# A change to a kernel

A Trainium2 kernel in Tile for eight cores. Each change is traced through the code before it is run; then its result is given, and at the end why.

## The inputs

From the reference program:

~~~python
D_MODEL = 1024
BATCH = 1
SEQ = 1024
DEPTH = 1
CONV_WIDTH = D_MODEL // 4
CONV_KSIZE = 31
ML_HEADS = 4
ML_HEAD_DIM = D_MODEL // 16
ML_WIDTH = ML_HEADS * ML_HEAD_DIM
ML_QK_CONV = 4
ML_CHUNK = 128
DA_HEADS = 4
DA_QK_DIM = D_MODEL // 16
DA_V_DIM = 2 * DA_QK_DIM
DA_WIDTH = DA_HEADS * DA_V_DIM
Q_BLOCK = 128
D_FF = 4 * D_MODEL
SPLIT_SIZES = (CONV_WIDTH, CONV_WIDTH,
               2 * ML_WIDTH, ML_WIDTH, ML_WIDTH,
               ML_HEADS, ML_HEADS,
               DA_HEADS * 2 * DA_QK_DIM, DA_HEADS * 2 * DA_QK_DIM, DA_WIDTH)
SPLIT_POINTS = tuple(int(p) for p in np.cumsum(SPLIT_SIZES)[:-1])
D_IN_PROJ = sum(SPLIT_SIZES)
DEEPNORM_ALPHA = (2 * DEPTH) ** 0.25
DEEPNORM_BETA = (8 * DEPTH) ** -0.25
LN_EPS = 1e-5
kernel_name = 'hymba_conv_mlstm_diffattn_deepnorm'
_first_inputs = setup_float32
_narrow_inputs = setup_float32
~~~

The reference program's inputs, by name, type and shape, before any split over the cores:

~~~text
x: bfloat16 [1, 1024, 1024]
w_in: bfloat16 [1, 1024, 3080]
b_igate: bfloat16 [1, 4]
b_fgate: bfloat16 [1, 4]
conv_dw_w: bfloat16 [1, 31, 256]
conv_dw_b: bfloat16 [1, 256]
conv_ln_g: bfloat16 [1, 256]
conv_ln_b: bfloat16 [1, 256]
conv_pw_w: bfloat16 [1, 256, 256]
conv_pw_b: bfloat16 [1, 256]
ml_conv_w: bfloat16 [1, 4, 512]
ml_conv_b: bfloat16 [1, 512]
ml_norm_g: bfloat16 [1, 256]
lam_q1: bfloat16 [1, 64]
lam_k1: bfloat16 [1, 64]
lam_q2: bfloat16 [1, 64]
lam_k2: bfloat16 [1, 64]
da_norm_g: bfloat16 [1, 128]
w_out: bfloat16 [1, 1024, 1024]
ln1_g: bfloat16 [1, 1024]
ln1_b: bfloat16 [1, 1024]
w_up: bfloat16 [1, 1024, 4096]
w_down: bfloat16 [1, 4096, 1024]
ln2_g: bfloat16 [1, 1024]
ln2_b: bfloat16 [1, 1024]
~~~

## The kernel

This version passes the check below. Parts that the changes do not touch are left out, as marked.

~~~python
from contextlib import ExitStack
import numpy as np
import ml_dtypes
import concourse.bass as bass
import concourse.tile as tile
from concourse import mybir
from concourse.libnrt import (
    PhysicalAddress,
    get_dma_mask_from_physical,
    logical_to_physical_core_id,
)
BF = mybir.dt.bfloat16
F32 = mybir.dt.float32
ALU = mybir.AluOpType
ACT = mybir.ActivationFunctionType
AX = mybir.AxisListType
ALPHA = 2.0 ** 0.25
EPS = 1e-5
LAM_INIT = 0.2
NEG = -1e30
KVW = 1024
def input_shard_spec():
    return {"w_up": (None, None, "hbm"), "w_down": (None, "hbm", None)}
def _phys(arm):
    base = arm.logical - arm.logical % 8
    return [
        logical_to_physical_core_id(base + r, arm.node_id_4, trn_type="TRN2")
        for r in range(8)
    ]
def _engines(src, dsts, most=16):
    legal = [[e for e in range(16) if get_dma_mask_from_physical(src, d) >> e & 1] for d in dsts]
    masks = [0] * len(dsts)
    counts = [0] * len(dsts)
    taken = set()
    want = [most] * len(dsts)
    progress = True
    while progress:
        progress = False
        order = sorted(range(len(dsts)), key=lambda i: (counts[i], len(legal[i])))
        for i in order:
            if counts[i] >= want[i]:
                continue
            free = [e for e in legal[i] if e not in taken]
            if not free:
                continue
            scarce = [e for e in free if sum(e in l for l in legal) == 1]
            e = (scarce or free)[0]
            taken.add(e)
            masks[i] |= 1 << e
            counts[i] += 1
            progress = True
            break
    return masks, counts
def _send(cc, arm, items, sem, local=None):
    phys = _phys(arm)
    me = arm.pa.phys
    masks, counts = _engines(me, [phys[r] for r, _, _ in items])
    tr = []
    for (r, dst, src), m in zip(items, masks):
        pa = PhysicalAddress.from_phys(phys[r])
        tr.append(
            bass.RemoteDMATransfer(
                dma_engine_mask=m,
                srcs=[src],
                dsts=[bass.Dst(dst, rid=pa.rid, pnc=pa.pnc, write_sem=sem.sem)],
            )
        )
    cc.remote_dma_fused(tr, local_sem=local)
    return counts
def _incoming(arm, senders):
    phys = _phys(arm)
    me = arm.logical % 8
    total = 0
    for r in range(8):
        t = senders(r)
        if me in t:
            _, counts = _engines(phys[r], [phys[x] for x in t])
            total += sum(c for c, x in zip(counts, t) if x == me)
    return total
def _chunk(r):
    p, b = r // 2, r % 2
    return 2 * p + (b ^ (p & 1))
# ... lines 83 to 115 left out
def kernel(tc, ins, outs):
    nc = tc.nc
    out = outs[0]
    V, S, G, T = nc.vector, nc.scalar, nc.gpsimd, nc.tensor
# ... lines 120 to 129 left out
    def after(dma, inst):
        tc.add_manual_dep(
            dma.ins,
            inst.ins.name,
            mybir.DependencyInfo(mybir.DependencyClass.Sync, mybir.DependencyReason.DATA),
            reason="load order",
        )
    with (
        tc.tile_pool(name="w", bufs=1) as wp,
        tc.tile_pool(name="act", bufs=1) as ap,
        tc.tile_pool(name="wk", bufs=2) as wk,
# ... lines 141 to 143 left out
    ):
        early = ExitStack()
        cur = [early.enter_context(tc.tile_pool(name="early", bufs=1, reuse_waits="tile"))]
        def big(name):
            return psA.tile([128, 1024], F32, name=name, tag="big")
        def mm(shape, name, dt=F32, tag="mm"):
            return psB.tile(shape, dt, name=name, tag=tag)
        def ac(shape, name, dt=F32):
            return mm(shape, name, dt, "ac")
        def sb(shape, name, dt=BF):
            return cur[0].tile(shape, dt, name=name)
        def keep(shape, name, dt=BF):
            return ap.tile(shape, dt, name=name)
        zer = keep([128, 512], "zer")
        V.memset(zer[:], 0.0)
        def wpool():
            return big("wps") if cold[0] else ac([128, 512], "wps")
        cold = [True]
        def warm(n):
            wps = wpool()
            for _ in range(n):
                T.matmul(wps[:, 0:512], zer[:, 0:128], zer[:], start=True, stop=True)
        warm(9)
        cb = wp.tile([128, 512], BF, name="cb_t")
        cf = wp.tile([128, 129], F32, name="cf_t")
        c4 = wp.tile([4, 644], F32, name="c4_t")
        pc = wp.tile([128, 66], F32, name="pc_t")
# ... lines 171 to 174 left out
        def row0(j):
            return (2 * j + par_b) * 128 if j % 2 == 0 else (2 * j + 1 - par_b) * 128
        def wcols(off, width):
            return w_in[:, bass.ds(off, width) if not isinstance(off, int) else slice(off, off + width)].rearrange(
                "(k p) c -> p k c", p=128
            )
        def head_cols(lo, n, width):
            v = w_in[:, lo : lo + n * 4 * width].rearrange("(k p) (g h c) -> p k g h c", p=128, g=n, h=4)
            return v[:, :, :, bass.ds(hd, 1), :].rearrange("p k g h c -> p k g (h c)")
# ... lines 184 to 239 left out
        G.dma_start(out=prm[0:31, :], in_=dw[:, 0:128])
        G.dma_start(out=prm[31:62, :], in_=dw[:, 128:256])
        G.dma_start(out=bi[:, 0:1], in_=ins["b_igate"][0:1, bass.ds(hd, 1)].broadcast_to([4, 1]))
        G.dma_start(out=bi[:, 1:2], in_=ins["b_fgate"][0:1, bass.ds(hd, 1)].broadcast_to([4, 1]))
        nc.sync.dma_start(out=prm2[0:1, :], in_=ins["da_norm_g"][:, :])
        nc.sync.dma_start(out=prm2[1:2, 0:64], in_=ins["ml_norm_g"][:, bass.ds(hd * 64, 64)])
        for r0, n in ((5, "conv_ln_g"), (7, "conv_ln_b"), (9, "conv_pw_b")):
            nc.sync.dma_start(out=prm2[r0 : r0 + 2, :], in_=ins[n][0].rearrange("(k p) -> k p", p=128))
        for r0, n in ((13, "ln1_g"), (21, "ln1_b")):
            nc.sync.dma_start(out=prm2[r0 : r0 + 8, :], in_=ins[n][0].rearrange("(k p) -> k p", p=128))
        nc.sync.dma_start(out=dwb[:], in_=ins["conv_dw_b"][:, :])
        ident = cb[:, 0:128]
        maskT = cb[:, 128:256]
        maskQ = cb[:, 256:384]
# ... lines 254 to 257 left out
        kv = sb([128, KVW], "kv")
        rkv = keep([128, KVW], "rkv")
        tst = sb([64, 4, 65], "tst", F32)
        rts = keep([64, 8, 65], "rts", F32)
        stt = sb([128, 4, 2], "stt", F32)
        rst = keep([128, 8, 2], "rst", F32)
        yml = sb([64, 4, 128], "yml")
        ryml = keep([128, 2, 128], "ryml")
        yda = sb([128, 4, 128], "yda")
        ryda = keep([128, 4, 128], "ryda")
        rx1 = keep([128, 8, 128], "rx1")
        rpar = keep([128, 1024], "rpar")
        cuts = ((0, 256), (256, 512), (512, 1024))
        gath = [[keep([128, 4, c1 - c0], f"gath{d}{h}") for h, (c0, c1) in enumerate(cuts)] for d in range(2)]
        for d in range(2):
            for h in range(3):
                V.memset(gath[d][h][:], 0.0)
        nhalf = keep([128, 4], "nhalf", F32)
        G.memset(nhalf[:], -0.5)
        epst = keep([128, 1], "epst", F32)
        G.memset(epst[:], EPS)
        with tc.collective(
            replica_groups=[list(range(8))],
            sems=14,
            shared_outs=[rkv[:], rts[:], rst[:], ryml[:], ryda[:], rx1[:], rpar[:]] + [t[:] for g in gath for t in g],
        ) as cc:
            def exchange(slot, items_of, senders, acquire, ns=None):
                for arm in tc.SwitchCoreId([mybir.EngineType.Pool], n=256):
                    me = arm.logical % 8
                    _send(cc, arm, items_of(me), cc.sems[slot])
                    n = _incoming(arm, senders)
                    cc.wait_inc(cc.sems[slot], n, acquire=acquire, expected_ns=ns)
            def quad(r):
                return [2 * q + r % 2 for q in range(4)]
            def partner(r):
                return [r ^ 1]
            wo = wp.tile([128, 8, 1024], BF, name="wo")
            wu = wp.tile([128, 8, 2048], BF, name="wu")
            wo = wp.tile([128, 8, 1024], BF, name="wo")
            wu = wp.tile([128, 8, 2048], BF, name="wu")
            mixer = ExitStack()
# ... lines 299 to 308 left out
            qT = sb([128, 2, 4, 128], "qT")
            pr = keep([128, 96], "pr", F32)
            dwh = sb([128, 62], "dwh", F32)
            mdiag = sb([128, 4, 128], "mdiag")
            diag = sb([128, 62, 128], "diag")
            idl = sb([128, 2, 128], "idl", F32)
            xc = keep([128, 1024], "xc")
            ida = keep([128, 2, 128], "ida")
            idr = sb([128, 128], "idr", F32)
# ... lines 318 to 327 left out
            def vdiag(n):
                for j in [next(dnext) for _ in range(n)]:
                    V.tensor_scalar(diag[:, j, :], ident, dwh[:, j : j + 1], None, ALU.mult)
            def sdiag(n):
                for j in [next(dnext) for _ in range(n)]:
                    S.activation(diag[:, j, :], ident, ACT.Copy, scale=dwh[:, j : j + 1])
            def gdiag(n):
                for j in [(next(dnext), next(dnext))[0] for _ in range(n)]:
                    G.tensor_tensor(
                        diag[:, j : j + 2, :],
                        ident.unsqueeze(1).broadcast_to([128, 2, 128]),
                        dwh[:, j : j + 2].unsqueeze(2).broadcast_to([128, 2, 128]),
                        ALU.mult,
                    )
            def kproj(c):
                for k in range(8):
                    T.matmul(kp[:, 128 * c : 128 * c + 128], wdk[:, k, :], xT[:, k, c, 32:160], start=k == 0, stop=k == 7)
# ... lines 345 to 360 left out
            prh = sb([128, 12], "prh", F32)
# ... lines 362 to 413 left out
            def mproj(hf):
                mp = ac([128, 2, 131], f"mp{hf}")
                for k in range(8):
                    T.matmul(mp[:], wmqk[:, k, :], xT[:, k, 2 * hf : 2 * hf + 2, 29:160], start=k == 0, stop=k == 7)
                V.tensor_copy(ms[:, 2 * hf : 2 * hf + 2, :], mp[:])
# ... lines 419 to 443 left out
            def qproj(lo, hi):
                for k in range(lo, hi):
                    T.matmul(qp[:, 0:512], wdq[:, k, :], xT[:, k, :, 32:160], start=k == 0, stop=k == 7)
# ... lines 447 to 460 left out
            V.tensor_copy(stt[:], stk[:, 0:8].rearrange("p (c q) -> p c q", q=2))
            exchange(
                10,
                lambda me: [(t, rst[:, 2 * c + ((me % 2) ^ (c & 1)), :], stt[:, c, :]) for t in (me, me ^ 1) for c in range(4)],
                lambda r: [t for t in (r, r ^ 1) for c in range(4)],
                [rst[:]],
# ... lines 467 to 470 left out
            pe = sb([128, 4], "pe", F32)
            V.tensor_tensor(pe[:], tok[:, 0, :], stt[:, :, 1], ALU.subtract)
            S.activation(pe[:], pe[:], ACT.Exp)
            S.mul(qT[64:128, 1].rearrange("p a b -> p (a b)"), qp[64:128, 0:512], 0.125)
# ... lines 475 to 477 left out
            G.tensor_copy(n3[0:4, :], ncm[:])
            G.tensor_tensor(ncm[:], ncm[:], n3[0:4, :], ALU.subtract)
            G.tensor_copy(cmm[:], ncm[:])
            G.tensor_copy(n3[32:36, :], cmm[:])
            G.tensor_tensor(n3[64:68, :], ncm[:], cmm[:], ALU.subtract)
            gdiag(1)
            oss = sb([128, 4], "oss", F32)
            ob = sb([128, 4, 128], "ob")
            att = {}
            def load_wu(i, inst):
                d = nc.sync.dma_start(
                    out=wu[:, :, 256 * i : 256 * i + 256],
                    in_=ins["w_up"][0, :, 256 * i : 256 * i + 256].rearrange("(k p) c -> p k c", p=128),
                )
                after(d, inst)
            def scores(j, mps=(0, 1)):
                w = 128 * (j + 1)
                if 0 in mps:
                    att[j] = {
                        "nm": wk.tile([128, 2], F32, name="nm"),
                        "ls": wk.tile([128, 2], F32, name="lsm"),
# ... lines 499 to 501 left out
                A = att[j]
                for mp in mps:
                    if j >= 2:
                        s1 = big("s1")
                        v = s1[:].rearrange("p (o k) -> p o k", o=2)[:, :, 0:w]
                    else:
                        if mp == 0:
                            A["s"] = big("s1")
# ... lines 510 to 514 left out
            def rowmax(j, mp=None):
                w, A = 128 * (j + 1), att[j]
                if mp is None:
                    V.tensor_reduce(
                        A["nm"][:], A["s"][:].rearrange("p (m k) -> p m k", m=2)[:, :, 0 : 2 * w], AX.X, ALU.max, negate=True
                    )
                else:
                    V.tensor_reduce(A["nm"][:, mp : mp + 1], A["v"][mp], AX.XY, ALU.max, negate=True)
            def expo(j, mp):
                A = att[j]
                S.activation(A["P"][:, mp], A["v"][mp], ACT.Exp, bias=A["nm"][:, mp : mp + 1], accum_out=A["ls"][:, mp : mp + 1])
            def norm(j):
                A = att[j]
                A["dg"] = wk.tile([128, 2, 128], BF, name="dg")
                rl = wk.tile([128, 2], F32, name="rl")
                V.reciprocal(rl[:], A["ls"][:])
                G.tensor_tensor(A["dg"][:], idl[:], rl[:].unsqueeze(2).broadcast_to([128, 2, 128]), ALU.mult)
            def tpose(j):
                A = att[j]
                dg = A["dg"]
                nb = 2 * (j + 1)
                Pb = A["P"][:].rearrange("p m o (b t) -> p m (o b) t", t=128)
                wT = sb([128, nb, 128], f"wT{j}")
                for h0 in range(0, nb, 4):
                    nn = min(4, nb - h0)
                    tt = mm([128, nn, 128], "tt")
                    for i in range(nn):
                        for mp in range(2):
                            T.matmul(tt[:, i, :], Pb[:, mp, h0 + i, :], dg[:, mp, :], start=mp == 0, stop=mp == 1)
                    S.copy(wT[:, h0 : h0 + nn, :], tt[:])
                A["wT"] = wT
            def pvmul(j):
                wT = att[j]["wT"]
                nb = 2 * (j + 1)
                for i in range(nb):
                    vt = kv if i <= j else rkv
                    c = i if i <= j else i - j - 1
                    T.matmul(oall[:, j, :], wT[:, i, :], vt[:, 512 + 128 * c : 640 + 128 * c], start=i == 0, stop=i == nb - 1)
            def osq(j):
                jk = wk.tile([128, 128], F32, name="jk")
                S.activation(jk[:], oall[:, j, :], ACT.Square, accum_out=oss[:, j : j + 1])
            def opow(j):
                js = slice(j, j + 2)
                V.tensor_scalar(oss[:, js], oss[:, js], 1.0 / 128, EPS, ALU.mult, ALU.add)
                G.tensor_tensor(oss[:, js], oss[:, js], nhalf[:, 0:2], ALU.pow)
            def oscale(j):
                js = slice(j, j + 2)
                V.tensor_tensor(ob[:, js], oall[:, js], oss[:, js].unsqueeze(2).broadcast_to([128, 2, 128]), ALU.mult)
            def oflip(j):
                js = slice(j, j + 2)
                obp = mm([128, 2, 128], "obp", BF)
                for q in range(2):
                    T.transpose(obp[:, q, :], ob[:, j + q, :], ident)
                V.tensor_scalar(yda[:, js, :], obp[:], gda[:, 0:1], None, ALU.mult)
            def taps(a, b):
                for i in range(a, b):
                    ct, t = i // 31, i % 31
                    o = cv[:, 128 * ct : 128 * ct + 128]
                    if t == 0:
                        T.matmul(o, ones_r, dwb[:, 128 * ct : 128 * ct + 128], start=True, stop=False)
                    T.matmul(o, yc[:, ct, 2 + t : 130 + t], diag[:, i, :], start=False, stop=t == 30)
            ktp = mm([128, 4, 64], "ktp", BF)
            for c in range(4):
                T.transpose(ktp[:, c, :], mkk[:, 128 * c : 128 * c + 128], ident[0:64, 0:64])
            ktok = sb([128, 4, 64], "ktok")
            V.tensor_copy(ktok[:], ktp[:])
            pv = sb([128, 4, 65], "pv")
            V.tensor_tensor(pv[:], mva[:], pe[:].unsqueeze(2).broadcast_to([128, 4, 65]), ALU.mult)
            yc = sb([128, 2, 160], "yc")
            def conv_in(ct, mid=None):
                cga = mm([128, 2, 160], f"cga{ct}")
                for q, w0 in ((0, 256), (1, 0)):
                    if q and mid is not None:
                        mid()
                    for k in range(8):
                        T.matmul(cga[:, q, :], wcga[:, k, w0 + 128 * ct : w0 + 128 * ct + 128], xcT[:, k, :], start=k == 0, stop=k == 7)
                return cga
            def conv_act(ct, cga):
                tg = wk.tile([128, 160], F32, name="tg")
                S.activation(tg[:], cga[:, 0, :], ACT.Tanh, scale=0.5)
                V.scalar_tensor_tensor(yc[:, ct, :], tg[:], 1.0, cga[:, 1, :], ALU.add, ALU.mult)
            cl = None
            def first_scores():
                scores(3, (0,))
                nonlocal cl
                cl = mm([64, 4, 65], "cl")
                for c in range(4):
                    T.matmul(cl[:, c, :], ktok[:, c, :], pv[:, c, :], start=True, stop=True)
                scores(3, (1,))
# ... lines 604 to 625 left out
            gda = sb([128, 1], "gda", F32)
# ... lines 627 to 637 left out
            sx = sb([128, 4, 8], "sx", F32)
            V.tensor_tensor(sx[:], gm.unsqueeze(1).broadcast_to([128, 4, 8]), vm, ALU.mult)
            zz = sb([128, 8], "zz", F32)
            V.tensor_tensor(zz[:], rst[:, :, 1], se[:], ALU.subtract)
            mpv = sb([128, 4], "mpv", F32)
            V.tensor_reduce(mpv[:], sx[:], AX.X, ALU.add)
            V.tensor_tensor(zz[:], zz[:], gm, ALU.add)
            zm = sb([128, 4, 8], "zm", F32)
            V.tensor_tensor(zm[:], zz[:].unsqueeze(1).broadcast_to([128, 4, 8]), nv, ALU.add)
            Z = sb([128, 4], "Z", F32)
            V.tensor_reduce(Z[:], zm[:], AX.X, ALU.max)
            V.tensor_scalar(Z[:], Z[:], 0.0, None, ALU.max)
            V.tensor_tensor(zm[:], zm[:], Z[:].unsqueeze(2).broadcast_to([128, 4, 8]), ALU.subtract)
            norm(3)
            gdiag(2)
# ... lines 653 to 655 left out
            for i in range(2):
                d = nc.sync.dma_start(
                    out=wo[:, 4 * i : 4 * i + 4, :],
                    in_=ins["w_out"][0, 512 * i : 512 * i + 512, :].rearrange("(k p) c -> p k c", p=128),
                )
                after(d, wse)
            for i in range(2):
                load_wu(i, wse)
            V.tensor_tensor(mpv[:], mpv[:], Z[:], ALU.add)
            conv_act(1, cga1)
            em = sb([128, 4, 128], "em")
            for c in range(4):
                S.activation(em[:, c, :], ep[:, c, :], ACT.Exp, bias=tok[:, 0, c : c + 1])
            qkp = ac([128, 4, 128], "qkp")
            for c in range(4):
                cs = slice(128 * c, 128 * c + 128)
                T.matmul(qkp[:, c, :], mkk[:, cs], mq[:, cs], start=True, stop=True)
            scores(2)
            tms = []
            for c in (3, 2, 1, 0):
                n = 2 * c + 1
                tm = sb([64, n, 65], f"tm{c}")
                G.tensor_tensor(
                    tm[:], rts[:, 0:n, :], ws[0:64, c, 0:n].unsqueeze(2).broadcast_to([64, n, 65]), ALU.mult
                )
                tms.append((c, tm))
            ex3 = sb([128, 3, 4], "ex3", F32)
            Mj = sb([128, 4], "Mj", F32)
            V.tensor_tensor(Mj[:], tok[:, 2, :], mpv[:], ALU.max)
            V.tensor_tensor(ex3[:, 0], tok[:, 2, :], Mj[:], ALU.subtract)
            V.tensor_tensor(ex3[:, 1], mpv[:], Mj[:], ALU.subtract)
            V.scalar_tensor_tensor(ex3[:, 2], Mj[:], -1.0, tok[:, 1, :], ALU.mult, ALU.subtract)
# ... lines 688 to 732 left out
            taps(10, 31)
            V.tensor_tensor(hm[:], hm[:], dn[:].unsqueeze(2).broadcast_to([128, 4, 64]), ALU.mult)
            hst = sb([128, 4, 6], "hst", F32)
            hmv = sb([128, 4, 2], "hmv", F32)
            for u in range(4):
                V.bn_stats(hst[:, u, :], hm[:, u, :])
            norm(0)
            for u in range(4):
                V.bn_aggr(hmv[:, u, :], hst[:, u, :])
            hrs = sb([128, 4], "hrs", F32)
            V.tensor_scalar(hrs[:], hmv[:, :, 1], EPS, None, ALU.add)
            G.tensor_tensor(hrs[:], hrs[:], nhalf[:], ALU.pow)
            pvmul(2)
            osq(2)
            tpose(1)
            taps(31, 40)
            tpose(0)
            taps(40, 62)
            pvmul(1)
            opow(2)
            hnb = sb([128, 4], "hnb", F32)
            V.scalar_tensor_tensor(hnb[:], hmv[:, :, 0], -1.0, hrs[:], ALU.mult, ALU.mult)
            hb_ = sb([128, 4, 64], "hb_")
            for u in range(4):
                if u % 2:
                    S.activation(hb_[:, u, :], hm[:, u, :], ACT.Identity, bias=hnb[:, u : u + 1], scale=hrs[:, u : u + 1])
                else:
                    V.tensor_scalar(hb_[:, u, :], hm[:, u, :], hmv[:, u, 0:1], hrs[:, u : u + 1], ALU.subtract, ALU.mult)
            cst = sb([128, 6], "cst", F32)
            cmv = sb([128, 2], "cmv", F32)
            V.bn_stats(cst[:], cv[:])
            V.bn_aggr(cmv[:], cst[:])
            crs = sb([128, 1], "crs", F32)
            V.tensor_scalar(crs[:], cmv[:, 1:2], EPS, None, ALU.add)
            G.tensor_tensor(crs[:], crs[:], nhalf[:, 0:1], ALU.pow)
            osq(1)
            hbp = mm([64, 4, 128], "hbp", BF)
            for c in range(4):
                T.transpose(hbp[:, c, :], hb_[:, c, :], ident)
            pvmul(0)
            osq(0)
            V.tensor_scalar(yml[:], hbp[:], pr[0:64, 68:69], None, ALU.mult)
            exchange(
                2,
                lambda me: [
                    (t, ryml[64 * (me // 2 % 2) : 64 * (me // 2 % 2) + 64, me // 4, :], yml[:, t // 2, :]) for t in quad(me)
                ],
                quad,
                [ryml[:]],
                3000,
            )
            oscale(2)
            opow(0)
            cn = sb([128, 256], "cn")
            V.tensor_scalar(cn[:], cv[:], cmv[:, 0:1], crs[:, 0:1], ALU.subtract, ALU.mult)
            oflip(2)
            cnp = mm([128, 2, 128], "cnp", BF)
            for ct in range(2):
                T.transpose(cnp[:, ct, :], cn[:, 128 * ct : 128 * ct + 128], ident)
            oscale(0)
            oflip(0)
            exchange(
                3,
                lambda me: [(t, ryda[:, me // 2, :], yda[:, t // 2, :]) for t in quad(me)],
                quad,
                [ryda[:]],
                3000,
            )
            pos = [big(f"op{n}")[:, 0:512] for n in range(2)]
            def oproj(n, lhs, start, stop):
                for i, (l, r) in enumerate(lhs):
                    m = T.matmul(
                        pos[n], l, r[:, 512 * n : 512 * n + 512], start=start and i == 0, stop=stop and i == len(lhs) - 1
                    )
                return m
            for n in range(2):
                oproj(n, [(ida[:, t, :], xc) for t in range(2)], True, False)
            cold[0] = False
            warm(1)
            cs_ = sb([128, 2, 128], "cs_")
            for ct in range(2):
                t2 = wk.tile([128, 128], F32, name="t2")
                S.activation(t2[:], cnp[:, ct, :], ACT.Tanh, bias=prh[:, 8 + ct : 9 + ct], scale=prh[:, 6 + ct : 7 + ct])
                z2 = wk.tile([128, 128], F32, name="z2")
                S.activation(z2[:], cnp[:, ct, :], ACT.Identity, bias=pr[:, 74 + ct : 75 + ct], scale=pr[:, 72 + ct : 73 + ct])
                V.scalar_tensor_tensor(cs_[:, ct, :], t2[:], 1.0, z2[:], ALU.add, ALU.mult)
            ycT = sb([128, 2, 128], "ycT")
            for ot in range(2):
                pwp = mm([128, 128], f"pwp{ot}")
                for ct in range(2):
                    T.matmul(pwp[:], pww[:, ct, 128 * ot : 128 * ot + 128], cs_[:, ct, :], start=ct == 0, stop=ct == 1)
                if ot:
                    V.tensor_scalar(ycT[:, ot, :], pwp[:], 0.5, pr[:, 76 + ot : 77 + ot], ALU.mult, ALU.add)
                else:
                    S.activation(ycT[:, ot, :], pwp[:], ACT.Identity, bias=pr[:, 76 + ot : 77 + ot], scale=0.5)
            dum2 = keep([128, 1], "dum2", F32)
            S.activation(dum2[:], epst[:], ACT.Abs_reciprocal_sqrt, bias=epst[:, 0:1])
            for n in range(2):
                oproj(n, [(ryml[:, i, :], wo[:, 2 + i, :]) for i in range(2)], False, False)
            warm(2)
            tail = [(ycT[:, i, :], wo[:, i, :]) for i in range(2)] + [(ryda[:, i, :], wo[:, 4 + i, :]) for i in range(4)]
            for n in range(2):
                m = oproj(n, tail, False, True)
                if n == 0:
                    for i in range(2, 8):
                        load_wu(i, m)
            early.close()
            cur[0] = stack.enter_context(tc.tile_pool(name="late", bufs=1, reuse_waits="tile"))
            lnb = {n: sb([128, 1024], f"b_{n}") for n in ("ln1_g", "ln1_b", "ln2_g", "ln2_b")}
            wd = sb([128, 16, 1024], "wd")
            pre = [sb([128, 512], f"pre{n}", F32) for n in range(2)]
            x1T = sb([128, 8, 128], "x1T")
            par = sb([128, 1024], "par")
            def load_wd(i, inst):
                d = nc.sync.dma_start(
                    out=wd[:, 2 * i : 2 * i + 2, :],
                    in_=ins["w_down"][0, 256 * i : 256 * i + 256, :].rearrange("(k p) c -> p k c", p=128),
                )
                after(d, inst)
            def layer_norm(stat, name):
                mv = sb([128, 2], f"mv{name}", F32)
                V.bn_aggr(mv[:], stat[:])
                rs = sb([128, 1], f"rs{name}", F32)
                S.activation(rs[:], mv[:, 1:2], ACT.Abs_reciprocal_sqrt, bias=epst[:, 0:1])
                return mv, rs
            st1 = sb([128, 2, 6], "st1", F32)
            for n in range(2):
                i1 = V.bn_stats(st1[:, n, :], pos[n])
                if n == 0:
                    for nm in ("ln1_g", "ln1_b"):
                        d = nc.sync.dma_start(out=lnb[nm][:], in_=ins[nm][0:1, :].broadcast_to([128, 1024]))
                        after(d, i1)
            mv1, rs1 = layer_norm(st1, "1")
            xn1 = [sb([128, 512], f"xn1{n}") for n in range(2)]
            nb1 = sb([128, 1], "nb1", F32)
            V.scalar_tensor_tensor(nb1[:], mv1[:, 0:1], -1.0, rs1[:], ALU.mult, ALU.mult)
            warm(8)
            for n in range(2):
                if n:
                    S.activation(xn1[n][:], pos[n], ACT.Identity, bias=nb1[:, 0:1], scale=rs1[:, 0:1])
                else:
                    V.tensor_scalar(xn1[n][:], pos[n], mv1[:, 0:1], rs1[:, 0:1], ALU.subtract, ALU.mult)
            for k0, k1 in ((0, 5), (5, 8)):
                xtp = ac([128, k1 - k0, 128], "xtp", BF)
                for k in range(k0, k1):
                    T.transpose(xtp[:, k - k0, :], xn1[k // 4][:, 128 * (k % 4) : 128 * (k % 4) + 128], ident)
                for k in range(k0, k1):
                    if k0:
                        S.activation(
                            x1T[:, k, :], xtp[:, k - k0, :], ACT.Identity, bias=pr[:, 88 + k : 89 + k], scale=pr[:, 80 + k : 81 + k]
                        )
                    else:
                        V.tensor_scalar(
                            x1T[:, k, :], xtp[:, k - k0, :], pr[:, 80 + k : 81 + k], pr[:, 88 + k : 89 + k], ALU.mult, ALU.add
                        )
            exchange(4, lambda me: [(me ^ 1, rx1[:], x1T[:])], partner, [rx1[:]], 3000)
            ax = [sb([128, 512], f"ax{n}", F32) for n in range(2)]
            for n in range(2):
                ns = slice(512 * n, 512 * n + 512)
                G.tensor_tensor(ax[n][:], xn1[n][:], lnb["ln1_g"][:, ns], ALU.mult)
                G.tensor_tensor(ax[n][:], ax[n][:], lnb["ln1_b"][:, ns], ALU.add)
            hT = {}
            for nm, src in (("own", x1T), ("oth", rx1)):
                hT[nm] = [sb([128, 4, 128], f"h_{nm}{g}") for g in range(4)]
                for g in range(4):
                    up = mm([128, 4, 128], "up")
                    for j in range(4):
                        f = 4 * g + j
                        for k in range(8):
                            T.matmul(up[:, j, :], wu[:, k, 128 * f : 128 * f + 128], src[:, k, :], start=k == 0, stop=k == 7)
                    rl = wk.tile([128, 4, 128], BF, name="rl")
                    i1 = S.activation(rl[:], up[:], ACT.Relu)
                    V.tensor_tensor(hT[nm][g][:], rl[:], rl[:], ALU.mult)
                    if nm == "own":
                        load_wd(2 * g, i1)
                        load_wd(2 * g + 1, i1)
                    if nm == "own" and g == 3:
                        for n2 in ("ln2_g", "ln2_b"):
                            d = nc.sync.dma_start(out=lnb[n2][:], in_=ins[n2][0:1, :].broadcast_to([128, 1024]))
                            after(d, i1)
            def down(h, n, name):
                d = mm([128, 512], name)
                for f in range(16):
                    T.matmul(d[:], h[f // 4][:, f % 4, :], wd[:, f, 512 * n : 512 * n + 512], start=f == 0, stop=f == 15)
                return d
            for n in range(2):
                do = down(hT["oth"], n, "do")
                (S.copy if n else V.tensor_copy)(par[:, 512 * n : 512 * n + 512], do[:])
            exchange(5, lambda me: [(me ^ 1, rpar[:], par[:])], partner, [rpar[:]], 3000)
            st2 = sb([128, 4, 6], "st2", F32)
            for n in range(2):
                ns = slice(512 * n, 512 * n + 512)
                V.scalar_tensor_tensor(ax[n][:], ax[n][:], ALPHA, rpar[:, ns], ALU.mult, ALU.add)
            for g, (c0, c1) in enumerate(((0, 512), (512, 768), (768, 896), (896, 1024))):
                n, o = c0 // 512, c0 % 512
                cs = slice(o, o + c1 - c0)
                dm = mm([128, c1 - c0], "dm")
                for f in range(16):
                    T.matmul(dm[:], hT["own"][f // 4][:, f % 4, :], wd[:, f, c0:c1], start=f == 0, stop=f == 15)
                V.tensor_tensor(pre[n][:, cs], dm[:], ax[n][:, cs], ALU.add)
                V.bn_stats(st2[:, g, :], pre[n][:, cs])
            mv2, rs2 = layer_norm(st2, "2")
            o_d = out.rearrange("b (d r p) c -> p d (b r) c", p=128, d=2)
            yo = [sb([128, c1 - c0], f"yo{h}") for h, (c0, c1) in enumerate(cuts)]
            for h, (c0, c1) in enumerate(cuts):
                n, cs = c0 // 512, slice(c0 % 512, c0 % 512 + c1 - c0)
                V.scalar_tensor_tensor(
                    ax[n][:, cs], pre[n][:, cs], mv2[:, 0:1], lnb["ln2_g"][:, c0:c1], ALU.subtract, ALU.mult
                )
                V.scalar_tensor_tensor(
                    yo[h][:], ax[n][:, cs], rs2[:, 0:1], lnb["ln2_b"][:, c0:c1], ALU.mult, ALU.add
                )
                last = h == len(cuts) - 1
                for arm in tc.SwitchCoreId([mybir.EngineType.Pool], n=256):
                    me = arm.logical % 8
                    if me:
                        counts = _send(
                            cc,
                            arm,
                            [(0, gath[me // 4][h][:, _chunk(me) % 4, :], yo[h][:])],
                            cc.sems[6 + 2 * h + me // 4 if h < 2 else 11 + me // 4],
                            cc.sems[13],
                        )
                        if last:
                            cc.wait_inc(
                                cc.sems[13],
                                3 * sum(counts),
                                acquire_for_writing=[t[:] for t in yo],
                                block_collective=True,
                            )
                    else:
                        for d in range(2):
                            cc.wait_inc(
                                cc.sems[6 + 2 * h + d if h < 2 else 11 + d],
                                _incoming(arm, lambda r, d=d: [0] if r and r // 4 == d else []),
                                acquire=[gath[d][h][:]],
                            )
            with tc.If(pid == 0):
                def put(h, d=None):
                    c0, c1 = cuts[h]
                    if d is None:
                        nc.sync.dma_start(out=o_d[:, 0, 0, c0:c1], in_=yo[h][:])
                    else:
                        nc.sync.dma_start(out=o_d[:, d, 1 - d : 4, c0:c1], in_=gath[d][h][:, 1 - d : 4, :])
                for h, d in ((0, None), (1, None), (0, 0), (0, 1), (2, None), (1, 0), (1, 1), (2, 0), (2, 1)):
                    put(h, d)
            mixer.close()
~~~

## The check

Each version is built for the chip and then run in the instruction-level simulator with its race detector on. The run must end, and the outputs must be finite and agree with the reference within bounds. A version can fail by a data race, a semaphore race, a deadlock, NaN or inf, wrong values, a read of memory that it has not written, or a refusal by the build. The simulator fills memory that was never written with NaN and refuses most reads of bytes that still belong to an earlier tile. Tile gives a tile its slot at its first write; tiles of one tag take their slots in the order in which the code first writes them, while other ready work may be reordered; a deadlock over slots is found when the kernel is built.

## Change 1, to the kernel above

~~~diff
--- before.py
+++ after.py
@@ -261,16 +261,16 @@
         rts = keep([64, 8, 65], "rts", F32)
         stt = sb([128, 4, 2], "stt", F32)
         rst = keep([128, 8, 2], "rst", F32)
-        yml = sb([64, 4, 128], "yml")
+        yml = keep([64, 4, 128], "yml")
         ryml = keep([128, 2, 128], "ryml")
-        yda = sb([128, 4, 128], "yda")
+        yda = keep([128, 4, 128], "yda")
         ryda = keep([128, 4, 128], "ryda")
         rx1 = keep([128, 8, 128], "rx1")
         rpar = keep([128, 1024], "rpar")
-        cuts = ((0, 256), (256, 512), (512, 1024))
+        cuts = ((0, 256), (256, 512), (512, 768), (768, 1024))
         gath = [[keep([128, 4, c1 - c0], f"gath{d}{h}") for h, (c0, c1) in enumerate(cuts)] for d in range(2)]
         for d in range(2):
-            for h in range(3):
+            for h in range(4):
                 V.memset(gath[d][h][:], 0.0)
         nhalf = keep([128, 4], "nhalf", F32)
         G.memset(nhalf[:], -0.5)
@@ -278,13 +278,16 @@
         G.memset(epst[:], EPS)
         with tc.collective(
             replica_groups=[list(range(8))],
-            sems=14,
+            sems=16,
             shared_outs=[rkv[:], rts[:], rst[:], ryml[:], ryda[:], rx1[:], rpar[:]] + [t[:] for g in gath for t in g],
         ) as cc:
-            def exchange(slot, items_of, senders, acquire, ns=None):
+            sent = {}
+            def exchange(slot, items_of, senders, acquire, ns=None, local=None):
                 for arm in tc.SwitchCoreId([mybir.EngineType.Pool], n=256):
                     me = arm.logical % 8
-                    _send(cc, arm, items_of(me), cc.sems[slot])
+                    counts = _send(cc, arm, items_of(me), cc.sems[slot], local)
+                    if local is not None:
+                        sent[me] = sent.get(me, 0) + sum(counts)
                     n = _incoming(arm, senders)
                     cc.wait_inc(cc.sems[slot], n, acquire=acquire, expected_ns=ns)
             def quad(r):
@@ -481,7 +484,10 @@
             G.tensor_copy(n3[32:36, :], cmm[:])
             G.tensor_tensor(n3[64:68, :], ncm[:], cmm[:], ALU.subtract)
             gdiag(1)
-            oss = sb([128, 4], "oss", F32)
+            oss = sb([128, 5], "oss", F32)
+            crs = oss[:, 2:3]
+            def oi(j):
+                return j + j // 2
             ob = sb([128, 4, 128], "ob")
             att = {}
             def load_wu(i, inst):
@@ -552,14 +558,15 @@
                     T.matmul(oall[:, j, :], wT[:, i, :], vt[:, 512 + 128 * c : 640 + 128 * c], start=i == 0, stop=i == nb - 1)
             def osq(j):
                 jk = wk.tile([128, 128], F32, name="jk")
-                S.activation(jk[:], oall[:, j, :], ACT.Square, accum_out=oss[:, j : j + 1])
-            def opow(j):
-                js = slice(j, j + 2)
+                S.activation(jk[:], oall[:, j, :], ACT.Square, accum_out=oss[:, oi(j) : oi(j) + 1])
+            def oeps(j):
+                js = slice(oi(j), oi(j) + 2)
                 V.tensor_scalar(oss[:, js], oss[:, js], 1.0 / 128, EPS, ALU.mult, ALU.add)
-                G.tensor_tensor(oss[:, js], oss[:, js], nhalf[:, 0:2], ALU.pow)
             def oscale(j):
                 js = slice(j, j + 2)
-                V.tensor_tensor(ob[:, js], oall[:, js], oss[:, js].unsqueeze(2).broadcast_to([128, 2, 128]), ALU.mult)
+                V.tensor_tensor(
+                    ob[:, js], oall[:, js], oss[:, oi(j) : oi(j) + 2].unsqueeze(2).broadcast_to([128, 2, 128]), ALU.mult
+                )
             def oflip(j):
                 js = slice(j, j + 2)
                 obp = mm([128, 2, 128], "obp", BF)
@@ -659,7 +666,7 @@
                     in_=ins["w_out"][0, 512 * i : 512 * i + 512, :].rearrange("(k p) c -> p k c", p=128),
                 )
                 after(d, wse)
-            for i in range(2):
+            for i in range(4):
                 load_wu(i, wse)
             V.tensor_tensor(mpv[:], mpv[:], Z[:], ALU.add)
             conv_act(1, cga1)
@@ -749,7 +756,9 @@
             tpose(0)
             taps(40, 62)
             pvmul(1)
-            opow(2)
+            pvmul(0)
+            oeps(2)
+            G.tensor_tensor(oss[:, 3:5], oss[:, 3:5], nhalf[:, 0:2], ALU.pow)
             hnb = sb([128, 4], "hnb", F32)
             V.scalar_tensor_tensor(hnb[:], hmv[:, :, 0], -1.0, hrs[:], ALU.mult, ALU.mult)
             hb_ = sb([128, 4, 64], "hb_")
@@ -758,19 +767,19 @@
                     S.activation(hb_[:, u, :], hm[:, u, :], ACT.Identity, bias=hnb[:, u : u + 1], scale=hrs[:, u : u + 1])
                 else:
                     V.tensor_scalar(hb_[:, u, :], hm[:, u, :], hmv[:, u, 0:1], hrs[:, u : u + 1], ALU.subtract, ALU.mult)
+            oscale(2)
+            osq(1)
+            osq(0)
             cst = sb([128, 6], "cst", F32)
             cmv = sb([128, 2], "cmv", F32)
             V.bn_stats(cst[:], cv[:])
             V.bn_aggr(cmv[:], cst[:])
-            crs = sb([128, 1], "crs", F32)
-            V.tensor_scalar(crs[:], cmv[:, 1:2], EPS, None, ALU.add)
-            G.tensor_tensor(crs[:], crs[:], nhalf[:, 0:1], ALU.pow)
-            osq(1)
+            oeps(0)
+            V.tensor_scalar(crs, cmv[:, 1:2], EPS, None, ALU.add)
+            G.tensor_tensor(oss[:, 0:3], oss[:, 0:3], nhalf[:, 0:3], ALU.pow)
             hbp = mm([64, 4, 128], "hbp", BF)
             for c in range(4):
                 T.transpose(hbp[:, c, :], hb_[:, c, :], ident)
-            pvmul(0)
-            osq(0)
             V.tensor_scalar(yml[:], hbp[:], pr[0:64, 68:69], None, ALU.mult)
             exchange(
                 2,
@@ -780,42 +789,56 @@
                 quad,
                 [ryml[:]],
                 3000,
+                cc.sems[15],
             )
-            oscale(2)
-            opow(0)
-            cn = sb([128, 256], "cn")
-            V.tensor_scalar(cn[:], cv[:], cmv[:, 0:1], crs[:, 0:1], ALU.subtract, ALU.mult)
             oflip(2)
-            cnp = mm([128, 2, 128], "cnp", BF)
+            warm(2)
+            pos = [big(f"op{n}")[:, 0:512] for n in range(2)]
+            def oproj(n, lhs, start, stop, c0=0, c1=512):
+                for i, (l, r) in enumerate(lhs):
+                    m = T.matmul(
+                        pos[n][:, c0:c1],
+                        l,
+                        r[:, 512 * n + c0 : 512 * n + c1],
+                        start=start and i == 0,
+                        stop=stop and i == len(lhs) - 1,
+                    )
+                return m
+            for n in range(2):
+                oproj(n, [(ida[:, t, :], xc) for t in range(2)], True, False)
+            cold[0] = False
+            cn = [sb([128, 128], f"cn{ct}") for ct in range(2)]
+            cnp = [None, None]
             for ct in range(2):
-                T.transpose(cnp[:, ct, :], cn[:, 128 * ct : 128 * ct + 128], ident)
-            oscale(0)
-            oflip(0)
+                V.tensor_scalar(cn[ct][:], cv[:, 128 * ct : 128 * ct + 128], cmv[:, 0:1], crs, ALU.subtract, ALU.mult)
+                S.activation(ob[:, ct, :], oall[:, ct, :], ACT.Copy, scale=oss[:, ct : ct + 1])
+            for ct in range(2):
+                cnp[ct] = mm([128, 128], f"cnp{ct}", BF)
+                T.transpose(cnp[ct][:], cn[ct][:], ident)
+            obp = ac([128, 2, 128], "obp0", BF)
+            for q in range(2):
+                T.transpose(obp[:, q, :], ob[:, q, :], ident)
+            yd0 = V.tensor_scalar(yda[:, 0:2, :], obp[:], gda[:, 0:1], None, ALU.mult)
+            for i in range(4, 8):
+                load_wu(i, yd0)
             exchange(
                 3,
                 lambda me: [(t, ryda[:, me // 2, :], yda[:, t // 2, :]) for t in quad(me)],
                 quad,
                 [ryda[:]],
                 3000,
+                cc.sems[15],
             )
-            pos = [big(f"op{n}")[:, 0:512] for n in range(2)]
-            def oproj(n, lhs, start, stop):
-                for i, (l, r) in enumerate(lhs):
-                    m = T.matmul(
-                        pos[n], l, r[:, 512 * n : 512 * n + 512], start=start and i == 0, stop=stop and i == len(lhs) - 1
-                    )
-                return m
-            for n in range(2):
-                oproj(n, [(ida[:, t, :], xc) for t in range(2)], True, False)
-            cold[0] = False
-            warm(1)
+            warm(4)
             cs_ = sb([128, 2, 128], "cs_")
+            t2 = [wk.tile([128, 128], F32, name="t2") for _ in range(2)]
+            z2 = [wk.tile([128, 128], F32, name="z2") for _ in range(2)]
             for ct in range(2):
-                t2 = wk.tile([128, 128], F32, name="t2")
-                S.activation(t2[:], cnp[:, ct, :], ACT.Tanh, bias=prh[:, 8 + ct : 9 + ct], scale=prh[:, 6 + ct : 7 + ct])
-                z2 = wk.tile([128, 128], F32, name="z2")
-                S.activation(z2[:], cnp[:, ct, :], ACT.Identity, bias=pr[:, 74 + ct : 75 + ct], scale=pr[:, 72 + ct : 73 + ct])
-                V.scalar_tensor_tensor(cs_[:, ct, :], t2[:], 1.0, z2[:], ALU.add, ALU.mult)
+                S.activation(t2[ct][:], cnp[ct][:], ACT.Tanh, bias=prh[:, 8 + ct : 9 + ct], scale=prh[:, 6 + ct : 7 + ct])
+                o = 1 - ct
+                V.tensor_scalar(z2[o][:], cnp[o][:], pr[:, 72 + o : 73 + o], pr[:, 74 + o : 75 + o], ALU.mult, ALU.add)
+            for ct in range(2):
+                V.scalar_tensor_tensor(cs_[:, ct, :], t2[ct][:], 1.0, z2[ct][:], ALU.add, ALU.mult)
             ycT = sb([128, 2, 128], "ycT")
             for ot in range(2):
                 pwp = mm([128, 128], f"pwp{ot}")
@@ -829,13 +852,10 @@
             S.activation(dum2[:], epst[:], ACT.Abs_reciprocal_sqrt, bias=epst[:, 0:1])
             for n in range(2):
                 oproj(n, [(ryml[:, i, :], wo[:, 2 + i, :]) for i in range(2)], False, False)
-            warm(2)
             tail = [(ycT[:, i, :], wo[:, i, :]) for i in range(2)] + [(ryda[:, i, :], wo[:, 4 + i, :]) for i in range(4)]
-            for n in range(2):
-                m = oproj(n, tail, False, True)
-                if n == 0:
-                    for i in range(2, 8):
-                        load_wu(i, m)
+            oproj(0, tail, False, True)
+            for c0 in (0, 256):
+                oproj(1, tail, False, c0 > 0, c0, c0 + 256)
             early.close()
             cur[0] = stack.enter_context(tc.tile_pool(name="late", bufs=1, reuse_waits="tile"))
             lnb = {n: sb([128, 1024], f"b_{n}") for n in ("ln1_g", "ln1_b", "ln2_g", "ln2_b")}
@@ -855,27 +875,28 @@
                 rs = sb([128, 1], f"rs{name}", F32)
                 S.activation(rs[:], mv[:, 1:2], ACT.Abs_reciprocal_sqrt, bias=epst[:, 0:1])
                 return mv, rs
-            st1 = sb([128, 2, 6], "st1", F32)
-            for n in range(2):
-                i1 = V.bn_stats(st1[:, n, :], pos[n])
-                if n == 0:
+            st1 = sb([128, 3, 6], "st1", F32)
+            for g, (n, c0, c1) in enumerate(((0, 0, 512), (1, 0, 256), (1, 256, 512))):
+                i1 = V.bn_stats(st1[:, g, :], pos[n][:, c0:c1])
+                if g == 0:
                     for nm in ("ln1_g", "ln1_b"):
                         d = nc.sync.dma_start(out=lnb[nm][:], in_=ins[nm][0:1, :].broadcast_to([128, 1024]))
                         after(d, i1)
             mv1, rs1 = layer_norm(st1, "1")
-            xn1 = [sb([128, 512], f"xn1{n}") for n in range(2)]
+            xn1 = [sb([128, 256], f"xn1{n}") for n in range(4)]
             nb1 = sb([128, 1], "nb1", F32)
             V.scalar_tensor_tensor(nb1[:], mv1[:, 0:1], -1.0, rs1[:], ALU.mult, ALU.mult)
-            warm(8)
-            for n in range(2):
-                if n:
-                    S.activation(xn1[n][:], pos[n], ACT.Identity, bias=nb1[:, 0:1], scale=rs1[:, 0:1])
+            warm(5)
+            for n in range(4):
+                src = pos[n // 2][:, 256 * (n % 2) : 256 * (n % 2) + 256]
+                if n >= 2:
+                    S.activation(xn1[n][:], src, ACT.Identity, bias=nb1[:, 0:1], scale=rs1[:, 0:1])
                 else:
-                    V.tensor_scalar(xn1[n][:], pos[n], mv1[:, 0:1], rs1[:, 0:1], ALU.subtract, ALU.mult)
+                    V.tensor_scalar(xn1[n][:], src, mv1[:, 0:1], rs1[:, 0:1], ALU.subtract, ALU.mult)
             for k0, k1 in ((0, 5), (5, 8)):
                 xtp = ac([128, k1 - k0, 128], "xtp", BF)
                 for k in range(k0, k1):
-                    T.transpose(xtp[:, k - k0, :], xn1[k // 4][:, 128 * (k % 4) : 128 * (k % 4) + 128], ident)
+                    T.transpose(xtp[:, k - k0, :], xn1[k // 2][:, 128 * (k % 2) : 128 * (k % 2) + 128], ident)
                 for k in range(k0, k1):
                     if k0:
                         S.activation(
@@ -887,10 +908,11 @@
                         )
             exchange(4, lambda me: [(me ^ 1, rx1[:], x1T[:])], partner, [rx1[:]], 3000)
             ax = [sb([128, 512], f"ax{n}", F32) for n in range(2)]
-            for n in range(2):
-                ns = slice(512 * n, 512 * n + 512)
-                G.tensor_tensor(ax[n][:], xn1[n][:], lnb["ln1_g"][:, ns], ALU.mult)
-                G.tensor_tensor(ax[n][:], ax[n][:], lnb["ln1_b"][:, ns], ALU.add)
+            for q in range(4):
+                ns = slice(256 * q, 256 * q + 256)
+                a = ax[q // 2][:, 256 * (q % 2) : 256 * (q % 2) + 256]
+                G.tensor_tensor(a, xn1[q][:], lnb["ln1_g"][:, ns], ALU.mult)
+                G.tensor_tensor(a, a, lnb["ln1_b"][:, ns], ALU.add)
             hT = {}
             for nm, src in (("own", x1T), ("oth", rx1)):
                 hT[nm] = [sb([128, 4, 128], f"h_{nm}{g}") for g in range(4)]
@@ -933,6 +955,9 @@
                 V.bn_stats(st2[:, g, :], pre[n][:, cs])
             mv2, rs2 = layer_norm(st2, "2")
             o_d = out.rearrange("b (d r p) c -> p d (b r) c", p=128, d=2)
+            def gsem(h, d):
+                s_ = 6 + 2 * h + d
+                return s_ + (s_ >= 10)
             yo = [sb([128, c1 - c0], f"yo{h}") for h, (c0, c1) in enumerate(cuts)]
             for h, (c0, c1) in enumerate(cuts):
                 n, cs = c0 // 512, slice(c0 % 512, c0 % 512 + c1 - c0)
@@ -950,20 +975,22 @@
                             cc,
                             arm,
                             [(0, gath[me // 4][h][:, _chunk(me) % 4, :], yo[h][:])],
-                            cc.sems[6 + 2 * h + me // 4 if h < 2 else 11 + me // 4],
-                            cc.sems[13],
+                            cc.sems[gsem(h, me // 4)],
+                            cc.sems[15],
                         )
                         if last:
                             cc.wait_inc(
-                                cc.sems[13],
-                                3 * sum(counts),
-                                acquire_for_writing=[t[:] for t in yo],
+                                cc.sems[15],
+                                4 * sum(counts) + sent.get(me, 0),
+                                acquire_for_writing=[t[:] for t in yo] + [yml[:], yda[:]],
                                 block_collective=True,
                             )
                     else:
+                        if last:
+                            cc.wait_inc(cc.sems[15], sent.get(me, 0), acquire_for_writing=[yml[:], yda[:]], block_collective=True)
                         for d in range(2):
                             cc.wait_inc(
-                                cc.sems[6 + 2 * h + d if h < 2 else 11 + d],
+                                cc.sems[gsem(h, d)],
                                 _incoming(arm, lambda r, d=d: [0] if r and r // 4 == d else []),
                                 acquire=[gath[d][h][:]],
                             )
@@ -974,6 +1001,19 @@
                         nc.sync.dma_start(out=o_d[:, 0, 0, c0:c1], in_=yo[h][:])
                     else:
                         nc.sync.dma_start(out=o_d[:, d, 1 - d : 4, c0:c1], in_=gath[d][h][:, 1 - d : 4, :])
-                for h, d in ((0, None), (1, None), (0, 0), (0, 1), (2, None), (1, 0), (1, 1), (2, 0), (2, 1)):
+                for h, d in (
+                    (0, None),
+                    (1, None),
+                    (0, 0),
+                    (0, 1),
+                    (2, None),
+                    (1, 0),
+                    (1, 1),
+                    (3, None),
+                    (2, 0),
+                    (2, 1),
+                    (3, 0),
+                    (3, 1),
+                ):
                     put(h, d)
             mixer.close()
~~~

### Trace

1. The hunks in order.
 - `yml` and `yda` move from `sb` (early) to `keep`. `cuts` goes from 3 to 4 parts, so there are 8 `gath` tiles and the memset loop runs to 4.
 - `sems=16`. `exchange` gains `local` and the dict `sent`.
 - `oss` becomes [128,5], `crs = oss[:, 2:3]`, and `oi` is new. `opow` is replaced by `oeps` with the pow written outside.
 - `load_wu` for slices 2 and 3 moves to `wse`; slices 4 to 7 follow `yd0`.
 - `pvmul(0)`, `osq(1)`, `osq(0)` and `oscale(2)` move up.
 - `pos`, `oproj` and the `xc` matmuls move up. `cn` and `cnp` split in two, and the 0/1 half of `yda` goes through an `ac` tile.
 - `t2`/`z2` become lists, with `z2` on VectorE.
 - The tail of `oproj(1)` is split into two column halves, `st1` has three groups, and `xn1` has four tiles.
 - `gsem`, the final waits on `cc.sems[15]` and the list of `put` calls change.

2. Columns of `oss`. `oi(j)=j+j//2` gives 0, 1, 3, 4 for j = 0..3. `osq(2)` writes column 3; the printed `osq(1)` and `osq(0)` write 1 and 0. Does column 4 get written before `oeps(2)` reads 3:5? That needs `osq(3)`, which lies in the left-out lines; the old `opow(2)` needed it as well, and it now indexes through `oi`. `oeps(0)` covers 0:2 and the `crs` line writes column 2, so `G.tensor_tensor(oss[:, 0:3], oss[:, 0:3], nhalf[:, 0:3], ALU.pow)` reads three written columns. `nhalf` has four columns, memset whole. Column 2 holds variance plus EPS, as the old `crs` did. `oscale(2)` reads 3:5 and the two ACT copies read 0 and 1. All five columns agree.

3. The moved `pvmul(0)`. It needs `att[0]["wT"]`, made by `tpose(0)`, two code lines before `pvmul(1)`; `tpose(0)` needs `norm(0)`, which is earlier still. Could its `start=True` spoil an open group in the bank of `oall`? The Trainium skill's PSUM page says that a first matmul clears the bits of the whole bank. `pvmul(1)` is finished by then on the in-order matmul stream, and its data stay. `taps(40, 62)` closes `cv` before either one, so even a shared bank would not hurt. `osq(0)` follows `pvmul(0)` and reads finished data.

4. The early `pos`. `warm(2)` runs with `cold[0]` True, so it takes a `big` slot; then `op0` and `op1` take `big`. The allocations of `oall` and `cv` are left out. Suppose either held a `big` slot: does a reader of it wait on TensorE work behind `oproj`? The remaining readers are `V.tensor_scalar(cn[ct]...)` and `S.activation(ob[:, ct, :], oall[:, ct, :], ACT.Copy, ...)`. Their inputs are `cmv`, `crs` and `oss`, whose writers run on VectorE, GpSimd and ScalarE over data of earlier matmuls. Nothing points back to `oproj`, so such a wait ends. The same reasoning covers `obp0` if it takes an `ac` slot from `cv` or `oall`: every reader is written before it.

5. The `mm` tag. `cnp0` and `cnp1` are alive together, because `z2[1]` is written from `cnp1` in trip 0 and `z2[0]` from `cnp0` in trip 1. With one slot, `cnp1` would wait on `cnp0`, whose VectorE reader sits behind the reader of `cnp1`. Is there one slot only? `cl` is opened inside `first_scores`; the depth of psB is left out. The old code could drop `cnp` early, so this is a new need for two slots. Two `big` slots of two banks take four of eight banks, which leaves four; two each for `mm` and `ac` fit. The printed lines give no ground for fewer. `pwp0` and `pwp1` come after `cs_`, when both `cnp` are released.

6. Operand legality. `cnp` and `obp0` are BF transposes of BF data with unit step and even counts. ACT Copy with a [128,1] scale is the form `sdiag` has. `z2` on VectorE has one PSUM input and two F32 pointer scalars of one dtype. GpSimd touches only `oss` and `nhalf` in SBUF. `t2` and `z2` take two tiles per tag from `wk`, whose `bufs=2` holds them.

7. Split accumulation in `op1`. The only start is the `xc` pair over all 512 columns. `ryml` follows without start, then the tail on 0:256 and on 256:512. Every column gets 2+2+6 products, and no second start clears bits. Stop has no effect on the chip. Does `bn_stats` on 0:256 collide with matmuls on 256:512? It comes after both halves in code, and Tile serialises two engines in one bank of a tensor. Groups of 512, 256 and 256 cover 1024, in the unequal form that `st2` already has.

8. `xn1`. Tile n reads `pos[n // 2]` at 256·(n%2). Transpose k=5 reads `xn1[2]` columns 128:256, which is column 640, as it should be. `ax` at q=3 writes `ax[1][:, 256:512]` with `lnb` 768:1024.

9. Weight loads. Slices 0..3 after `wse` and 4..7 after `yd0` cover 2048 columns of `wu` once each, before `up`.

10. Semaphores. `gsem` gives 6, 7, 8, 9, then 10→11, 11→12, 12→13, 13→14. Slot 10 stays with the `rst` exchange, and 15 is the local one, inside `sems=16`. The old local 13 is now a gather semaphore only. Each gather semaphore has one round of increments and one wait.

11. Count on semaphore 15. Exchanges 2 and 3 each add `sum(counts)` locally; the old constant `3 * sum(counts)` shows that rule for one send per cut. There are now four cuts, so `4 * sum(counts) + sent.get(me, 0)`. Core 0 sends no gather and waits for `sent` alone. The only wait comes at the full total, so no partial count can satisfy it. Is `sent` correct? It is keyed by `me` and summed at each visited arm. With eight arms it is exactly the two exchanges. If `SwitchCoreId(..., n=256)` were to visit several logical ids with equal `me`, the sum would be a multiple and the wait would never end. The meaning of `n` is not printed and the Trainium skill does not say, so this stays open as a hazard.

12. Lifetime of sources. `yml` and `yda` outlive `early.close()` and are reacquired in the final waits. `keep` grows by 2048 bytes per partition and early shrinks by as much. The late pool now lies beside that growth; its printed tiles are near 64 KiB and `wo` plus `wu` 48 KiB, far from 208 KiB.

13. Outputs. The put list holds all twelve pairs. Cut 3 uses n=1 and columns 256:512, and all `gath` tiles are memset and shared.

14. Weighing. No printed line breaks order, values or space. The riskiest new access is the wait on `cc.sems[15]`; it closes through `sent[me] = sent.get(me, 0) + sum(counts)` if one arm exists per core, with a hang as the alternative. The two live `cnp` tiles rank next. The forecast is a pass, with deadlock as the main rival.

Verdict before the run: it passes the check (chance of passing: 64 in 100).

### Result

The version deadlocked.

~~~text
concourse.bass_interp.DeadlockException: Deadlock detected!
 Core 5 deadlocked waiting for Sem97 (barrier_Pool_Activation_PE_DVE_SP_release), sem=0 is_ge 1 in instruction I-12660
 Core 5 deadlocked waiting for Sem97 (barrier_Pool_Activation_PE_DVE_SP_release), sem=0 is_ge 1 in instruction I-12658
~~~

## Trying a fix

Step 11's open hazard is the likely fault: arms repeating a `me` inflate `sent[me]`, so the blocking wait on `cc.sems[15]` cannot end. Core 5's Pool then never reaches its barrier, and Sem97 stays at 0 for I-12660 and I-12658. The total must come from one arm alone.

~~~diff
--- before.py
+++ after.py
@@ -282,11 +282,11 @@
             shared_outs=[rkv[:], rts[:], rst[:], ryml[:], ryda[:], rx1[:], rpar[:]] + [t[:] for g in gath for t in g],
         ) as cc:
-            sent = {}
+            def owed(arm):
+                phys = _phys(arm)
+                return 2 * sum(_engines(arm.pa.phys, [phys[r] for r in quad(arm.logical % 8)])[1])
             def exchange(slot, items_of, senders, acquire, ns=None, local=None):
                 for arm in tc.SwitchCoreId([mybir.EngineType.Pool], n=256):
                     me = arm.logical % 8
-                    counts = _send(cc, arm, items_of(me), cc.sems[slot], local)
-                    if local is not None:
-                        sent[me] = sent.get(me, 0) + sum(counts)
+                    _send(cc, arm, items_of(me), cc.sems[slot], local)
                     n = _incoming(arm, senders)
                     cc.wait_inc(cc.sems[slot], n, acquire=acquire, expected_ns=ns)
@@ -982,5 +982,5 @@
                             cc.wait_inc(
                                 cc.sems[15],
-                                4 * sum(counts) + sent.get(me, 0),
+                                4 * sum(counts) + owed(arm),
                                 acquire_for_writing=[t[:] for t in yo] + [yml[:], yda[:]],
                                 block_collective=True,
@@ -988,5 +988,5 @@
                     else:
                         if last:
-                            cc.wait_inc(cc.sems[15], sent.get(me, 0), acquire_for_writing=[yml[:], yda[:]], block_collective=True)
+                            cc.wait_inc(cc.sems[15], owed(arm), acquire_for_writing=[yml[:], yda[:]], block_collective=True)
                         for d in range(2):
                             cc.wait_inc(
~~~

Both sends on slot 15 before the gather go to `quad(me)` in that order, so twice the engine count of that list is what one core receives locally, however many arms the build visits. The gather adds four more sends outside core 0. The risk is a second fault behind the hang: a race on the reused sources, a different local count for a fused send of four transfers, or wrong values. These weigh less than the repeated sum. Chance of passing: 82 in 100.

The patched version passed the check.

The pass confirms that the total taken from the arm itself ends the wait, and the new risks of the forecast did not show; the patched version was not run on a chip. This is a cure: `owed(arm)` gives what the two fused sends add locally, and the final blocking waits stay. Nothing of the change is given up but the dict. The printed lines show no second place that carries a total from Switch to Switch.

## Why change 1 failed

`sent` is filled while the program is traced, but a core executes one arm per exchange. With `n=256` read as 256 arms with logical ids 0 to 255, and `me = arm.logical % 8`, 32 arms share each key, so exchanges 2 and 3 put 64 addends into it where the core makes two. Before the change, `3 * sum(counts)` used the `counts` of its own arm. A chip would hang too: the Trainium skill's page on debugging hangs lists an unsatisfiable semaphore wait as a usual cause (not run).

The trace in hindsight. Step 11 reached the deciding line and named the right hazard: "visit several logical ids with equal `me`". It left that open because the meaning of `n` "is not printed", and step 14 closed the wait on the condition that "one arm exists per core", which nothing had established.

The printed code points to the answer, and the patched version bears it out: with one arm per key, `sent.get(me, 0)` would equal `owed(arm)`, and both versions would announce the same totals. `_phys` computes `base = arm.logical - arm.logical % 8`, and every arm takes `me = arm.logical % 8`; both would be pointless if logical ids stopped at 7.

Step 11's "With eight arms it is exactly the two exchanges" is true only under its condition, which this kernel does not meet. Step 14's "No printed line breaks order, values or space" is false, because the printed line that fills `sent` gives the last wait a total that is never reached. Step 6's "GpSimd touches only `oss` and `nhalf` in SBUF" overlooks the changed `G.tensor_tensor(a, ...)` lines, but their operands are SBUF tiles too, so nothing turns on it. The two live `cnp` tiles of step 5, ranked second in step 14, are no fault: the patched version keeps them. The sums in steps 7, 10, 12 and 13 recount correctly.

To carry over. When Python code inside a per-core Switch accumulates a count that a later wait uses, check how many traced arms share its key, because a core runs only one arm. Where the core's own sends raise the semaphore, as on `cc.sems[15]`, the total must hold only what that arm's path adds: for example, compute it from the arm itself, or keep it under a key that no other arm shares.
